# A change to a kernel

A Trainium2 kernel in Tile. Each change is traced through the code before it is run; then its result is given, and at the end why.

## The inputs

From the reference program:

~~~python
D_MODEL = 1024
BATCH = 1
SEQ = 512
DEPTH = 1
DEC_BATCH = 8
DEC_SEQ = 4
PAST_LEN = 512
PAGE_SIZE = 128
HEAD_DIM = 64
N_ATTN_HEADS = D_MODEL // (2 * HEAD_DIM)
N_GDN_HEADS = D_MODEL // (2 * HEAD_DIM)
ATTN_WIDTH = N_ATTN_HEADS * HEAD_DIM
GDN_WIDTH = N_GDN_HEADS * HEAD_DIM
DILATED_PATTERNS = ((128, 1), (512, 4), (2048, 16))
MAX_WINDOW = 2048
T5_BUCKETS = 32
T5_MAX_EXACT = T5_BUCKETS // 2
T5_MAX_DIST = MAX_WINDOW
CONV_WIDTH = 4
GDN_CHUNK = 64
D_FF = 2816
IN_COLS = 3 * ATTN_WIDTH + 3 * GDN_WIDTH + GDN_WIDTH + 2 * N_GDN_HEADS
LN_EPS = 1e-5
RMS_EPS = 1e-6
kernel_name = 'hymba_dilated_gdn_macaron_deepnorm_step'
~~~

The reference program's inputs, by name, type and shape:

~~~text
x_prompt: float32 [1, 512, 1024]
x_sample: float32 [8, 4, 1024]
cache_attn_k: float32 [1, 8, 512, 8, 64]
cache_attn_v: float32 [1, 8, 512, 8, 64]
state_gdn: float32 [1, 8, 8, 64, 64]
state_conv: float32 [1, 8, 3, 1536]
rel_bias: float32 [32, 8]
ln1_g: float32 [1, 1024]
ln1_b: float32 [1, 1024]
ffn1_w_gate: float32 [1, 1024, 2816]
ffn1_w_up: float32 [1, 1024, 2816]
ffn1_w_down: float32 [1, 2816, 1024]
w_in: float32 [1, 1024, 3600]
w_out: float32 [1, 1024, 1024]
gdn_conv_w: float32 [1, 4, 1536]
gdn_a_log: float32 [1, 8]
gdn_dt_bias: float32 [1, 8]
gdn_norm_w: float32 [1, 64]
ln2_g: float32 [1, 1024]
ln2_b: float32 [1, 1024]
ffn2_w_gate: float32 [1, 1024, 2816]
ffn2_w_up: float32 [1, 1024, 2816]
ffn2_w_down: float32 [1, 2816, 1024]
ln3_g: float32 [1, 1024]
ln3_b: float32 [1, 1024]
~~~

## The kernel

This version passes the check below. Parts that the changes do not touch are left out, as marked.

~~~python
import math
from contextlib import ExitStack
import numpy as np
import concourse.bass as bass
import concourse.tile as tile
from concourse import mybir
from concourse._compat import with_exitstack
from concourse.tile_scheduler_rust import get_on_chip_tiles_read_by_instruction as tiles_read
from concourse.tile_scheduler_rust import get_on_chip_tiles_written_by_instruction as tiles_written
F32 = mybir.dt.float32
F32R = mybir.dt.float32r
I32 = mybir.dt.int32
AF = mybir.ActivationFunctionType
ALU = mybir.AluOpType
AX = mybir.AxisListType
PSUM = bass.MemoryType.PSUM
DRAM = bass.MemoryType.DRAM
D = 1024
SEQ = 512
NB = 8
NT = 4
TOK = SEQ + NB * NT
HT = TOK // 2
H = 8
E = 64
FF = 2816
PARTS = ((0, 4), (4, 4), (8, 4), (12, 4), (16, 6))
LEAD_Q = 7
W = 512
HALVES = ((0, 256), (256, 288))
TILES = (((0, 128), (128, 128)), ((256, 128), (384, 128), (512, 32)))
NEG = -1.0e30
SLOTS = 63
LIGHT = 0.95
DF = 1.42
VL = 644
def constants():
# ... lines 38 to 51 left out
    four = lambda a: np.tile(f(a), (4, 1))
# ... lines 53 to 71 left out
def bucket_rows():
    d = 515 - np.arange(VL)
    n = np.maximum(d, 0)
    nf = np.maximum(n, 1).astype(np.float32)
    large = 16 + (np.log(nf / np.float32(16)) / np.float32(math.log(2048 / 16)) * np.float32(16)).astype(np.int32)
    bucket = np.where(n < 16, n, np.minimum(large, 31))
    c = (d <= 128).astype(np.int32) + ((d % 4 == 0) & (d <= 512)) + (d % 16 == 0)
    c = np.where(d < 0, 0, c)
    r = np.zeros((33, VL), np.float32)
    r[bucket, np.arange(VL)] = 1
    r[32] = np.where(c > 0, np.log(np.maximum(c, 1).astype(np.float32)), np.float32(NEG))
    return r
CONST, OFFS = constants()
BUCKET = bucket_rows()
class Weave:
    def __init__(self, banks, make, slots):
        self.free = [(0.0, i, tag) for tag, n in banks.items() for i in range(n)]
        self.make, self.slots, self.tags, self.got = make, slots, {}, []
        self.clock, self.posted, self.lanes, self.now, self.light = {}, {}, [], 0.0, 0.0
    def post(self, key):
        self.posted[key] = self.now
    def add(self, *gens, first=False):
        for g in gens:
            lane = [g, self.now, None]
            self.lanes.insert(0 if first else len(self.lanes), lane)
            self.step(lane, None)
    def bank(self):
        i, tag = self.got.pop()
        b = self.make(tag)
        self.tags[id(b)] = i, tag, b
        return b
    def step(self, lane, sent):
        self.now = lane[1]
        try:
            lane[2] = lane[0].send(sent)
        except StopIteration:
            lane[2] = None
# ... lines 109 to 176 left out
def trunk(ctx, tc, slots, x_prompt, x_sample, cache_k, cache_v, state_gdn, state_conv, rel_bias,
# ... lines 178 to 181 left out
    V, S, PE, GP, SY = nc.vector, nc.scalar, nc.tensor, nc.gpsimd, nc.sync
    alpha = 2.0 ** 0.25
    cp = ctx.enter_context(tc.tile_pool(name="cp", bufs=1))
    wp = ctx.enter_context(tc.tile_pool(name="wp", bufs=4))
    gp = ctx.enter_context(tc.tile_pool(name="gp", bufs=1))
    sp = ctx.enter_context(tc.tile_pool(name="sp", bufs=2))
    ps = ctx.enter_context(tc.tile_pool(name="ps", bufs=1, space=PSUM))
    dp = ctx.enter_context(tc.tile_pool(name="dp", bufs=1, space=DRAM))
    named = []
    def G(cols=TOK, dt=F32):
        tag = f"g{slots[len(named)]}" if slots else "g"
        t = gp.tile([128, TOK], dt, name="g", tag=tag, bufs=1 if slots else SLOTS)
        named.append(t.name)
        return t[:, :cols]
    def after(x, y):
        tc.add_manual_dep(x.ins, y.ins.name,
                          mybir.DependencyInfo(mybir.DependencyClass.NoSync, mybir.DependencyReason.DATA),
                          reason="issue order")
        return x
    turn = {"A": 0, "B": 0}
    in_bank, before = {}, {}
    def BK(tag="B"):
        if tag in turn:
            turn[tag] += 1
            tag += str(turn[tag] % 4)
        t = ps.tile([128, 512], F32, name="bank", tag=tag)
        before[t.name], in_bank[tag] = in_bank.get(tag), t.name
        return t
    scanned, wrote, readers = [0], {}, {}
    def scan():
        new = [i for b in nc.cur_f.blocks for i in b.instructions]
        for i in new[scanned[0]:]:
            for t in tiles_read(i):
                readers.setdefault(t.name, []).append(i)
            for t in tiles_written(i):
                wrote[t.name], readers[t.name] = i, []
        scanned[0] = len(new)
    def together(steps):
# ... lines 220 to 247 left out
        for n, w in need.items():
            if n not in mine and w.engine != first.ins.engine:
                tc.add_manual_dep(first.ins, n, mybir.DependencyInfo(mybir.DependencyClass.Sync, mybir.DependencyReason.DATA),
                                  reason="starts with the others")
    def small(cols, name, parts=128, bufs=2):
        return sp.tile([128, cols], F32, name=name, tag=name, bufs=bufs)[:parts]
    def dram(ap, offset, dims):
        return bass.AP(tensor=ap.tensor, offset=ap.offset + offset, ap=dims)
    last_mm = [None]
    def mm(out, l, r, start=True, stop=True, again=False):
        return PE.matmul(out, l, r, start=start, stop=stop, skip_group_check=again)
    def split(h, l, f, pool=False):
        S.copy(h, f)
        (GP if pool else V).tensor_tensor(l, f, h.bitcast(F32), op=ALU.subtract)
    cst = cp.tile([128, CONST.shape[1]], F32, name="cst")
    SY.dma_start(cst[:, :128], consts_in[:, :128])
    def C(name):
        o, n = OFFS[name]
        return cst[:, o:o + n]
    idt = C("ident")
    zero, bank = G(128), BK()
# ... lines 269 to 271 left out
    VU = cp.tile([128, 4, 512], F32, name="vu")
    fill = []
    def pull():
        while fill:
            try:
                return next(fill[0])
            except StopIteration:
                fill.pop(0)
    XF = [G(TOK) for _ in range(8)]
    XQ = {}
    X = []
    def xq(k, hf):
        return tuple(XQ[part, hf, k // 2][:, k % 2 * HT:k % 2 * HT + HT] for part in range(2))
    def put_x(k, hf, src=None):
        for part in range(2):
            if (part, hf, k // 2) not in XQ:
                XQ[part, hf, k // 2] = G(TOK, F32R)
        split(*xq(k, hf), XF[k][:, HT * hf:HT * hf + HT] if src is None else src)
    def load_x(hf, between=None):
        xt = {}
        for kk in range(2):
            if kk and between:
                between()
            for t0, n in TILES[hf]:
                t = xt[kk, t0] = G(512)
                src = x_prompt[0, t0:t0 + n] if t0 < SEQ else x_sample.rearrange("b t d -> (b t) d")
                SY.dma_start(t[:n], src[:, kk * 512:kk * 512 + 512])
        return xt
    def turn_x(hf, xt):
        h0, hn = HALVES[hf]
        for k in range(8):
            pt = BK()
            for t0, n in TILES[hf]:
                PE.transpose(pt[:, t0 - h0:t0 - h0 + n], xt[k // 4, t0][:n, (k % 4) * 128:(k % 4) * 128 + 128], idt[:n, :n])
            if hf:
                put_x(k, 1, pt[:, HT - h0:hn])
            (S.copy if k % 2 else V.tensor_copy)(XF[k][:, h0:h0 + hn], pt[:, :hn])
            if not hf:
                put_x(k, 0)
    gb = cp.tile([128, 4, 8], F32, name="gb")
    cw = cp.tile([128, 4, 12], F32, name="cw")
    nw = cp.tile([128, 1], F32, name="nw")
    hd = cp.tile([128, 2, 8], F32, name="hd")
    wba = G(256).rearrange("p (k m) -> p k m", k=8)
    rb = cp.tile([33, 8], F32, name="rb")
    bvec = dp.tile([8, VL], F32, name="bvec")
    brep = dp.tile([8, 128, VL], F32, name="brep")
    srow = dp.tile([32, 516], F32, name="srow")
    XS = [G(384).rearrange("p (c n) -> p c n", c=6) for _ in range(2)]
    def xs(c):
        return XS[c // 6][:, c % 6]
    def prepare():
# ... lines 324 to 334 left out
        for hp in range(2):
# ... lines 336 to 342 left out
        for q in range(2):
# ... lines 344 to 346 left out
            yield
            pb = BK()
            mm(pb[:8, :322], rb, oh[:33])
            bs = G(322)
            V.tensor_copy(bs[:8], pb[:8, :322])
            SY.dma_start(bvec[:, q * 322:q * 322 + 322], bs[:8])
        for h in range(8):
# ... lines 354 to 367 left out
    def WB(i):
        return wp.tile([128, 8, 256], F32, name=f"wf{i % 2}", bufs=1)
    def load_w(i, w, k0, nk, m0):
        f = WB(i)[:, :nk]
        load_cols(f, w, k0, m0)
        return f
    def load_cols(f, w, k0, m0):
        nk, nm = f.shape[1:]
        return SY.dma_start(f, w[k0 * 128:(k0 + nk) * 128, m0:m0 + nm].rearrange("(k p) m -> p k m", p=128))
    def halve(f, mi, pool=False):
        nk = f.shape[1]
        h = wp.tile([128, 8, 128], F32R, name="wh")[:, :nk]
        l = wp.tile([128, 8, 128], F32R, name="wl")[:, :nk]
        split(h, l, f[:, :, mi * 128:mi * 128 + 128], pool)
        return [(h[:, k], l[:, k]) for k in range(nk)]
# ... lines 383 to 397 left out
    def product(out, ws, rh, rl):
        n = len(ws)
        for k, (wh, wl) in enumerate(ws):
            mm(out, wh, rh(k), k == 0, False)
            mm(out, wh, rl(k), False, False)
            last_mm[0] = mm(out, wl, rh(k), False, k == n - 1)
    def rsqrt(out, x, scratch, steps=3, pool=False):
# ... lines 405 to 407 left out
        V.tensor_scalar(y.bitcast(I32), x.bitcast(I32), 1, None, op0=ALU.arith_shift_right)
        V.tensor_scalar(y.bitcast(I32), y.bitcast(I32), -1, 0x5F3759DF, op0=ALU.mult, op1=ALU.add)
        for it in range(steps):
            o = out if it == steps - 1 else y
            if pool:
                GP.tensor_tensor(a, y, y, op=ALU.mult)
# ... lines 414 to 420 left out
    class Norm:
        def __init__(self, R, hf, eps):
            self.R, self.hf, self.eps = R, hf, eps
            self.tiles = TILES[hf]
            self.banks, self.psum = {}, {}
            self.st = [small(18, "lnst", bufs=6).rearrange("p (a b) -> p a b", a=3) for _ in self.tiles]
        def stats(self, g, take=None):
            k0, k1 = ((0, 4), (4, 7), (7, 8))[g]
            for i, (t0, n) in enumerate(self.tiles):
                w0 = min(t0, TOK - 128)
                if k0 % 4 == 0:
                    self.banks[i, k0 // 4], self.psum[i] = G(512), take.pop(0) if take else BK("B")
                x, pt = self.banks[i, k0 // 4], self.psum[i]
                for k in range(k0, k1):
                    PE.transpose(pt[:, k % 4 * 128:k % 4 * 128 + 128], self.R[k][:, w0:w0 + 128], idt)
                cols = slice(k0 % 4 * 128, k0 % 4 * 128 + (k1 - k0) * 128)
                S.copy(x[:, cols], pt[:, cols])
                V.bn_stats(self.st[i][:, g], x[:, cols])
        def aggregate(self):
            n = len(self.tiles)
            mv = self.mv = small(12, "lnmv").rearrange("p (a b) -> p a b", a=4)
            for i in range(n):
                V.bn_aggr(mv[:, :2, i], self.st[i])
            V.tensor_scalar(mv[:, 3, :n], mv[:, 0, :n], -1.0, None, op0=ALU.mult)
        def scale(self):
            n = len(self.tiles)
            mv = self.mv
            V.tensor_scalar(mv[:, 1, :n], mv[:, 1, :n], self.eps, None, op0=ALU.add)
            rsqrt(mv[:, 2, :n], mv[:, 1, :n], "ln")
        def finish(self):
            n = len(self.tiles)
            self.aggregate()
            self.scale()
            V.tensor_mul(self.mv[:, 3, :n], self.mv[:, 3, :n], self.mv[:, 2, :n])
        def rows(self, i):
            t0, n = self.tiles[i]
            lo = t0 - min(t0, TOK - 128)
            return slice(lo, lo + n)
# ... lines 459 to 532 left out
        at = lambda i, part, k: t[i][part][k // 2][:, k % 2 * HT:k % 2 * HT + HT]
        return [lambda k, i=i: (at(i, 0, k), at(i, 1, k)) for i in range(4)]
    def ffn(wg, wu, wd, norm, load_first, pool):
        R = XF
        hid = [None] * 22
        T = []
        silus = {}
        ring, nbuf, sets = [], [2], [0]
        def quarter(src):
            if not ring:
                h, l = (wp.tile([128, 8, 128], F32R, name=x) for x in ("wh", "wl"))
                ring.extend(((h[:, 4:], l[:, 4:]), (h[:, :4], l[:, :4])))
            h, l = ring.pop()
            split(h, l, src)
            return [(h[:, k], l[:, k]) for k in range(4)]
        def product4(out, ws, xs_, start, stop=True):
            for k, (wh, wl) in enumerate(ws):
                xh, xl = xs_(k)
                i = mm(out, wh, xh, start and k == 0, False, again=not start)
                if k == 0 and last_mm[0] is not None:
                    after(i, last_mm[0])
                mm(out, wh, xl, False, False, again=not start)
                last_mm[0] = mm(out, wl, xh, False, stop and k == 3, again=not start)
        class First:
            def load(self):
                self.f = load_first()
            def prep(self):
                self.ws = [tuple(halve(f, mi, pool) for f in self.f) for mi in range(2)]
                yield
# ... lines 562 to 581 left out
        class Pair:
            def __init__(self, w, c, gate):
                self.w, self.c, self.gate = w, c, gate
            def load(self):
                self.f = load_w(nbuf[0], self.w, 0, 8, self.c * 128)
                nbuf[0] += 1
            def prep(self):
                f = self.f
                a11, a12, a21, a22 = f[:, :4, :128], f[:, 4:, :128], f[:, :4, 128:], f[:, 4:, 128:]
                s1, s2, s4 = (VU[:, i].rearrange("p (k m) -> p k m", m=128) for i in range(3))
                V.tensor_add(s1, a21, a22)
                V.tensor_sub(s2, s1, a11)
                GP.tensor_tensor(a21, a11, a21, op=ALU.subtract)
                GP.tensor_tensor(s4, a12, s2, op=ALU.subtract)
                self.p = {}
                for i, src in ((1, a11), (6, s2), (5, s1), (7, a21), (2, a12), (3, s4), (4, a22)):
                    self.p[i] = quarter(src)
                    yield
            def run(self):
# ... lines 601 to 612 left out
                times(1, a, True)
                S.copy(p1, a)
                yield
                times(6, b, True)
# ... lines 617 to 649 left out
        def add(o, hf, part, pd):
            r = R[o][:, HT * hf:HT * hf + HT]
            if part == 0:
                V.scalar_tensor_tensor(r, r, 2 * alpha, pd, op0=ALU.mult, op1=ALU.add)
            else:
                V.tensor_add(r, pd, r)
        def hid_of(c0, hf):
            return lambda k: tuple(h[:, HT * hf:HT * hf + HT] for h in hid[c0 + k])
        class Down:
            def __init__(self, part, o):
                self.part, self.o = part, o
            def load(self):
                self.f = [G(512).rearrange("p (k m) -> p k m", k=4) for _ in range(2)]
                for i, f in enumerate(self.f):
                    load_cols(f, wd, PARTS[self.part][0], (self.o + i) * 128)
            def prep(self):
                self.ws = []
                for f in self.f:
                    self.ws.append(quarter(f))
                    yield
            def run(self):
                sets[0] += 1
                for mi in range(2):
                    for hf in range(2):
                        pd = BK("AB"[sets[0] % 2])[:, :HT]
                        product4(pd, self.ws[mi], hid_of(PARTS[self.part][0], hf), True)
                        add(self.o + mi, hf, self.part, pd)
                    yield
        last = len(PARTS) - 1
        stages, waiting = [], []
        for part, (c0, nc_) in enumerate(PARTS):
            for c in range(c0, c0 + nc_, 2):
                for s in (Pair(wg, c, True), Pair(wu, c, False)) if c else (First(),):
                    stages.append(s)
# ... lines 684 to 691 left out
        def preps():
            for n, st in enumerate(stages[1:], 1):
                while loaded[0] < min(n + 2, len(stages) - 1):
                    loaded[0] += 1
                    stages[loaded[0]].load()
                for _ in st.prep():
                    yield
# ... lines 699 to 707 left out
        for o in range(0, 8, 2):
            c0, nc_ = PARTS[last]
            f = load_w(o // 2, wd, c0, nc_, o * 128)
            ws += [halve(f, mi) for mi in range(2)] if o < 4 else halve_pair(f)
        def one(w, o, hf):
            h0, hn = HALVES[hf]
            hs = hid[PARTS[last][0]:]
            pd = BK("A")[:, :hn]
            product(pd, w, lambda k: hs[k][0][:, h0:h0 + hn], lambda k: hs[k][1][:, h0:h0 + hn])
            V.tensor_add(R[o][:, h0:h0 + hn], pd, R[o][:, h0:h0 + hn])
# ... lines 718 to 726 left out
        def steps():
            turn_x(0, xb)
            yield
            yield from prepare()
# ... lines 731 to 733 left out
    x1d = dp.tile([128, 8, TOK], F32, name="x1d")
    def norm1(R, hf):
        if not x1:
            x1.extend((G(TOK, F32R), G(TOK, F32R)) for _ in range(8))
        return layernorm(R, hf, 0, 4e-5, x1, x1d)
# ... lines 739 to 741 left out
    win = w_in[0]
    def evac(eng, out, src):
        if eng == "ACT":
            return S.copy(out, src)
        return V.tensor_copy(out, src)
    raws = G(256)
    halves, KD, KG, YK, QT, IN, ZG, QA, KA, VA, VT, WT = ({} for _ in range(12))
    def use(first, c0):
        def put(mi, hf, bank):
            c = first[0], first[1] + mi
            halves[c, hf] = bank
            wv.post(("half", c, hf))
        return c0, put
    blocks = [use(("c", 4 * i + 2 * j), 1536 + 512 * i + 256 * j) for j, i in ((0, 0), (0, 1), (1, 0), (1, 1), (0, 2), (1, 2))]
    blocks += [use((kind, 2 * j), {"z": 3072, "v": 1024, "q": 0, "k": 512}[kind] + 256 * j)
               for kind, j in (("z", 0), ("z", 1), ("v", 0), ("v", 1), ("q", 0), ("k", 0), ("q", 1), ("k", 1))]
    NBLK = len(blocks)
    LEAD = 1
    wsp = {}
    def weights():
        for n, (c0, _) in enumerate(blocks):
            if n > 1:
                yield "DMA", 2.9
            f = load_w(n if n < 2 else 0, win, 0, 8, c0)
            for mi in range(2):
                if n > LEAD:
                    yield "wait", ("gemm", n - 1 - LEAD, mi)
                h = wp.tile([128, 8, 128], F32R, name="wh")
                l = wp.tile([128, 8, 128], F32R, name="wl")
                fm = f[:, :, mi * 128:mi * 128 + 128]
                yield "ACT", 0.95
                S.copy(h, fm)
                yield "DVE", 1.14
                V.tensor_sub(l, fm, h.bitcast(F32))
# ... lines 776 to 823 left out
    EX = [None]
    def conv(c):
        order = (1, 0) if c % 4 < 2 and c < 8 else (0, 1)
        for hf in order:
# ... lines 828 to 832 left out
            yield "ACT", 0.36 + 0.14 * hf, [bank]
            i = S.copy(xp[:, 3 + 256 * hf:259 + 256 * hf], bank[:, :256])
            if hf:
                S.copy(xs(c)[:, 24:56].rearrange("p (t b) -> p t b", t=4), bank[:, 256:288].rearrange("p (b t) -> p t b", t=4))
                GP.tensor_copy(xs(c)[:, 56:59], xp[:, 512:515])
            if hf == order[0]:
# ... lines 839 to 861 left out
        if c < 8:
            KD[c - 4] = G(512)
        evac(e, KD[c - 4] if c < 8 else VU[:, c - 8], pt)
        wv.post(("raw", c))
        if c > 7:
# ... lines 867 to 910 left out
    bas = cp.tile([128, 5, 2, 8], F32, name="bas")
    beta = cp.tile([128, 5, 8], F32, name="beta")
    gg = cp.tile([128, 5, 8], F32, name="gg")
    ea = cp.tile([128, 8], F32, name="ea")
    gs = cp.tile([32, 8], F32, name="gs")
    bs, ec, ed = (cp.tile([128, 2], F32, name=n) for n in ("bs", "ec", "ed"))
    egc = cp.tile([128, 4, 8], F32, name="egc")
    egs = cp.tile([128, 4, 8], F32, name="egs")
    egd = cp.tile([128, 4, 8], F32, name="egd")
    egl = cp.tile([128, 2, 4, 4], F32, name="egl")
    fk, fe, kn1, rq, rq2, sq0 = (cp.tile([128, 4, 8], F32, name=n) for n in ("fk", "fe", "kn1", "rq", "rq2", "sq0"))
    def gates():
# ... lines 923 to 925 left out
        for hf, (h0, hn) in enumerate(HALVES):
# ... lines 927 to 935 left out
            yield "ACT", 0.36, [p]
            S.copy(bac[:, h0:h0 + hn], p[:, :hn])
        yield "PE", 0.3, 1
        p = wv.bank()
# ... lines 940 to 952 left out
        S.activation(beta, bb, AF.Exp, scale=-1.0)
        S.activation(t2, t2, AF.Exp, scale=-1.0)
        yield "DVE", 0.7
        V.tensor_scalar(t2, t2, 1.0, None, op0=ALU.add)
        V.tensor_scalar(beta, beta, 1.0, None, op0=ALU.add)
# ... lines 958 to 960 left out
        for j in range(4):
            S.copy(bs[32 * j:32 * j + 32], beta[96:128, 4, 2 * j:2 * j + 2])
        yield "DVE", 0.3
        V.scalar_tensor_tensor(t1, t1, 0.0, t2, op0=ALU.max, op1=ALU.add)
# ... lines 965 to 970 left out
        for pp in range(2):
            r = slice(64 * pp, 64 * pp + 64)
            for hp in range(2):
                mm(pe[pp][64 * hp:64 * hp + 64, :16], C("ones")[r, r],
                   gg[r, :4].rearrange("p u (j t) -> p u j t", t=2)[:, :, :, hp])
        pv = p[:, :96].rearrange("p (i u h) -> p i u h", i=3, u=4)
        yield "DVE", 0.3
        gc = small(32, "gc").rearrange("p (u h) -> p u h", u=4)
        V.tensor_copy(gc, pv[:, 0])
        V.tensor_sub(gc, pv[:, 2], gc)
        S.copy(gs, gg[96:128, 4])
        yield "PE", 0.2
        for i, m in enumerate(("incl4", "ones4")):
# ... lines 984 to 988 left out
        yield "ACT", 1.5, [p] + pe
        S.activation(egc, pv[:, 0], AF.Exp)
        S.activation(egs, pv[:, 1], AF.Exp)
        S.activation(egd, gc, AF.Exp)
        for pp in range(2):
# ... lines 994 to 1016 left out
        yield "G", -1
    def decay(j):
        yield "G", 2
        e = yield "DVE|POOL", 0.8
        rg = G(512)
        hs = slice(2 * j, 2 * j + 2)
        (V if e == "DVE" else GP).tensor_tensor(v4(rg), C("incl")[:, None, None, :].to_broadcast([128, 4, 2, 64]),
                                                b64(gg[:, :4, hs]), op=ALU.mult)
        yield "PE", 0.85, 1
        pd = wv.bank()
        mm(pd, C("later"), rg)
        yield "ACT", 0.48, [pd]
        em = EM[j] = G(512)
        EX[0] = S.activation(em, pd, AF.Exp)
        wv.post(("exp", j))
        e = yield "DVE|POOL", 0.8
        (V if e == "DVE" else GP).tensor_tensor(v4(em), v4(em), C("incl")[:, None, None, :].to_broadcast([128, 4, 2, 64]),
                                                op=ALU.mult)
        wv.post(("decay", j))
        yield "G", -1
    EM, SD = {}, {}
    A21 = [G(512) for _ in range(2)]
    svd = dp.tile([2, 2, 4, 4, 2, 32, 32], F32, name="svd")
    xd = dp.tile([2, 2, 4, 4, 2, 32, 32], F32, name="xd")
    xtd = dp.tile([2, 2, 4, 4, 2, 32, 32], F32, name="xtd")
    def b64(ap):
        return ap[:, :, :, None].to_broadcast([128, 4, 2, 64])
    def v4(ap):
        return ap.rearrange("p (u t d) -> p u t d", u=4, t=2)
    def pair(j):
        yield "wait", ("raw", 4 + j)
        yield "G", 4
        q, k = QT[j], YK[j]
        hs = slice(2 * j, 2 * j + 2)
        yield "ACT", 0.55
        sq = G(512)
        S.activation(sq, KD[j], AF.Square)
        yield "DVE", 0.7
        ss = small(8, "dss")
        V.tensor_reduce(ss, v4(sq), axis=AX.X, op=ALU.add)
        V.tensor_scalar(ss, ss, 1e-6, None, op0=ALU.add)
        rr = small(8, "drr")
        yield "POOL", 3.3
# ... lines 1060 to 1069 left out
        e = yield "DVE|POOL", 0.8
        (V if e == "DVE" else GP).tensor_tensor(v4(em), v4(em), b64(f), op=ALU.mult)
        yield "PE", 2.0, 2
        pa = [wv.bank(), wv.bank()]
        for u in range(4):
            for p2 in range(2):
                for hp in range(2):
                    c0 = u * 128 + p2 * 64
                    l = k[64 * hp:64 * hp + 64, c0:c0 + 64]
                    o = pa[hp][64 * p2:64 * p2 + 64]
                    mm(o[:, u * 64:u * 64 + 64], l, l)
                    mm(o[:, 256 + u * 64:256 + u * 64 + 64], l, q[64 * hp:64 * hp + 64, c0:c0 + 64])
        at, it = G(512), G(512)
        pv = [pa[hp].rearrange("p (a u c) -> p a u c", a=2, u=4) for hp in range(2)]
        for hp in range(2):
            yield "DVE", 0.35
            V.tensor_tensor(v4(at)[:, :, hp], pv[hp][:, 0], v4(em)[:, :, hp], op=ALU.mult)
        for hp in range(2):
            yield "DVE", 0.35, [pa[hp]]
            V.tensor_tensor(v4(it)[:, :, hp], pv[hp][:, 1], v4(em)[:, :, hp], op=ALU.mult)
        IN[j] = it
        av = at.rearrange("p (n c) -> p n c", n=8)
        for p2 in range(2):
            for hf in range(2):
                r0 = 64 * p2 + 32 * hf
                SY.dma_start(svd[p2, hf, j].rearrange("u t s c -> s (u t) c"), av[r0:r0 + 32, :, 32 * hf:32 * hf + 32])
        for p2 in range(2):
            r = slice(64 * p2, 64 * p2 + 32)
            GP.tensor_copy(A21[j // 2][r, (j % 2) * 256:(j % 2) * 256 + 256].rearrange("p (n c) -> p n c", n=8),
                           av[r, :, 32:64])
        yield "T", 2.5
        yield "G", -5
        wv.post(("pair", j))
    def query_norms():
        for j in range(4):
            yield "wait", ("pair", j)
        for j in range(4):
            yield "G", 1
            yield "ACT", 0.55
            sq = G(512)
            S.activation(sq, QT[j], AF.Square)
            yield "PE", 0.43, 1
            pt = wv.bank()
# ... lines 1113 to 1115 left out
            ss = small(8, "qss")
            V.tensor_reduce(ss, v4(pt), axis=AX.X, op=ALU.add)
            for p2 in range(2):
                V.tensor_scalar(sq0[64 - 64 * p2:128 - 64 * p2, :, 2 * j:2 * j + 2],
                                ss[64 * p2:64 * p2 + 64].rearrange("p (u t) -> p u t", u=4), 1e-6, None, op0=ALU.add)
            yield "G", -1
        yield "POOL", 3.5
        flat = lambda a: a.rearrange("p u h -> p (u h)")
        rsqrt(flat(rq), flat(sq0), "q", pool=True)
        GP.tensor_tensor(rq2, rq, rq, op=ALU.mult)
        GP.tensor_scalar(rq, rq, E ** -0.5, None, op0=ALU.mult)
        wv.post("query norms")
    def scale(j):
        hs = slice(2 * j, 2 * j + 2)
        yield "wait", ("norms", j)
        for a, c, b, out in ((KD, 4, egc, KG), (VU, 8, kn1, None), (KD, 4, fe, None)):
            yield "wait", ("raw", c + j)
            if out is not None:
                yield "G", 1
                out[j] = G(512)
            yield "POOL", 1.05
            x = VU[:, j] if c == 8 else a[j]
            GP.tensor_tensor(v4(x if out is None else out[j]), v4(x), b64(b[:, :, hs]), op=ALU.mult)
        wv.post(("scaled", j))
    def inverse():
        for j in range(4):
            yield "wait", ("pair", j)
        sx = WB(1).rearrange("p a b -> p (a b)")
        sa = sx[:, :1024].rearrange("p (s c) -> p s c", s=32)
        xx = sx[:, 1024:].rearrange("p (c x) -> p c x", c=32)
        i = SY.dma_start(sa, svd.rearrange("a b j u t s c -> (a b j u t) s c"))
        after(GP.memset(xx, 0.0), i)
        GP.memset(sx[:, 1024:].rearrange("p n -> p n")[:, 0:1024:33], 1.0)
        yield "T", 3.0
        for s in range(31):
            n, m = 31 - s, s + 1
            yield "DVE", 0.25 + n * m * 0.002
            tmp = small(288, "tmp", bufs=4)[:, :n * m].rearrange("p (c x) -> p c x", c=n)
            V.tensor_tensor(tmp, sa[:, s, s + 1:, None].to_broadcast([128, n, m]),
                            xx[:, s:s + 1, :m].to_broadcast([128, n, m]), op=ALU.mult)
            V.tensor_tensor(xx[:, s + 1:, :m], xx[:, s + 1:, :m], tmp, op=ALU.subtract)
        SY.dma_start(xd.rearrange("a b j u t c x -> (a b j u t) c x"), xx)
        yield "DVE", 1.1
        V.tensor_copy(sa, xx.rearrange("p c x -> p x c"))
        SY.dma_start(xtd.rearrange("a b j u t x c -> (a b j u t) x c"), sa)
        yield "T", 2.5
        wv.post("inverse")
    XI = {}
# ... lines 1164 to 1172 left out
        for p2 in range(2):
# ... lines 1174 to 1186 left out
    def solve(j):
# ... lines 1188 to 1194 left out
        py = wv.bank()
# ... lines 1196 to 1203 left out
        for p2 in range(2):
# ... lines 1205 to 1213 left out
        for p2 in range(2):
# ... lines 1215 to 1218 left out
        for u in range(4):
            for hp in range(2):
                c0 = u * 128 + hp * 64
                for p2 in range(2):
                    r = slice(64 * p2, 64 * p2 + 64)
                    mm(pu[r, c0:c0 + 64], tt[r, c0:c0 + 64], VU[r, j, c0:c0 + 64])
        yield "ACT", 0.8, [pu]
        S.copy(VU[:, j], pu)
        yield "PE", 1.3, 2
        pw = [wv.bank(), wv.bank()]
        for u in range(4):
            for hp in range(2):
                c0 = u * 128 + hp * 64
                for p2 in range(2):
                    r = slice(64 * p2, 64 * p2 + 64)
                    mm(pw[p2][64 * hp:64 * hp + 64, u * 64:u * 64 + 64], KG[j][r, c0:c0 + 64], tt[r, c0:c0 + 64])
        w4 = WT[j].rearrange("p (u a c) -> p u a c", u=4, a=2)
        for p2 in range(2):
            yield "ACT", 0.35, [pw[p2]]
            S.copy(w4[:, :, p2], pw[p2][:, :256].rearrange("p (u c) -> p u c", u=4))
        wv.post(("solved", j))
        yield "G", -1
# ... lines 1241 to 1258 left out
    HH = [None] * 8
    HL = [None] * 8
    def recurrence():
# ... lines 1262 to 1264 left out
        ST = sp.tile([128, 4, 64], F32, name="state", bufs=2)
        V.memset(ST, 0.0)
        for u in range(4):
            ou = G(512)
            ov = ou.rearrange("p (j t e) -> p j t e", j=4, t=2)
            for p2 in range(2):
                i = 2 * u + p2
                r = slice(64 * p2, 64 * p2 + 64)
                ro = slice(64 - 64 * p2, 128 - 64 * p2)
                yield "PE", 1.4, 2
                pb = [wv.bank(), wv.bank()]
                for w, rows in ((WT, r), (QT, ro)):
                    for j in range(4):
                        for hp in range(2):
                            rh = slice(64 * hp, 64 * hp + 64)
                            mm(pb[hp][rows, j * 64:j * 64 + 64], w[j][rh, i * 64:i * 64 + 64], ST[rh, j])
                sn = sp.tile([128, 4, 64], F32, name="state", bufs=2)
                GP.tensor_tensor(sn, ST, egl[:, p2, u, :, None].to_broadcast([128, 4, 64]), op=ALU.mult)
                vn = G(512)
                vv = vn.rearrange("p (j t e) -> p j t e", j=4, t=2)
                yield "DVE", 0.7
                for hp in range(2):
                    V.tensor_tensor(vv[r, :, hp], VU[r, :, u * 128 + hp * 64:u * 128 + hp * 64 + 64], pb[hp][r, :256].rearrange("p (j e) -> p j e", j=4),
                                    op=ALU.subtract)
                yield "PE", 0.7, 2
                pk, pi = wv.bank(), wv.bank()
                for j in range(4):
                    for hp in range(2):
                        c0 = u * 128 + hp * 64
                        mm(pk[64 * hp:64 * hp + 64, j * 64:j * 64 + 64], KD[j][r, c0:c0 + 64], vv[r, j, hp])
                yield "DVE", 0.35, [pk]
                V.tensor_tensor(sn, pk[:, :256].rearrange("p (j e) -> p j e", j=4), sn, op=ALU.add)
                ST = sn
                wv.add(chunk_out(u, p2, vv, pb, pi, ov), first=True)
        for hp in range(2):
            GP.dma_start(sg_p[0, 0].rearrange("(j t) d e -> t d j e", t=2)[hp], ST[64 * hp:64 * hp + 64])
        yield "T", 6.0
        yield "G", -15
    def chunk_out(u, p2, vv, pb, pi, ov):
        r = slice(64 * p2, 64 * p2 + 64)
        ro = slice(64 - 64 * p2, 128 - 64 * p2)
        ou = ov.rearrange("p j t e -> p (j t e)")
        yield "PE", 0.7
        for j in range(4):
            for hp in range(2):
                c0 = u * 128 + hp * 64
                mm(pi[ro, (2 * j + hp) * 64:(2 * j + hp) * 64 + 64], IN[j][r, c0:c0 + 64], vv[r, j, hp])
        for hp in range(2):
            yield "DVE", 0.35, [pb[hp]]
            V.tensor_tensor(ov[ro, :, hp], pb[hp][ro, :256].rearrange("p (j e) -> p j e", j=4),
                            egs[ro, u, :].rearrange("p (j t) -> p j t", t=2)[:, :, hp, None].to_broadcast([64, 4, 64]),
                            op=ALU.mult)
        yield "DVE", 0.65, [pi]
        V.tensor_tensor(ou[ro], pi[ro], ou[ro], op=ALU.add)
        if p2 == 0:
            return
        yield "ACT", 0.55
        sq = G(512)
        S.activation(sq, ou, AF.Square)
        yield "DVE", 1.6
        ss = small(8, "oss")
        V.tensor_reduce(ss, sq.rearrange("p (h e) -> p h e", h=8), axis=AX.X, op=ALU.add)
        yield "wait", "query norms"
        V.tensor_mul(ss, ss, rq2[:, u])
        V.tensor_scalar(ss, ss, 1.0 / E ** 2, 1e-6, op0=ALU.mult, op1=ALU.add)
        rr = small(8, "orr")
        rsqrt(rr, ss, "d")
        V.tensor_mul(rr, rr, rq[:, u])
        for j in range(4):
            yield "wait", ("z", j)
        yield "POOL", 1.05
        GP.tensor_tensor(ou.rearrange("p (h e) -> p h e", h=8), ou.rearrange("p (h e) -> p h e", h=8),
                         rr[:, :, None].to_broadcast([128, 8, 64]), op=ALU.mult)
        yield "PE", 0.43, 1
        pt = wv.bank()
        for j in range(4):
            PE.transpose(pt[:, j * 128:j * 128 + 128], ou[:, j * 128:j * 128 + 128], idt)
        for j in range(4):
            yield ("DVE", 0.4) if j < 3 else ("DVE", 0.4, [pt])
            for a in range(2):
                z = ZG[j][:, u * 128 + 64 * a:u * 128 + 64 * a + 64]
                V.tensor_tensor(z, pt[:, j * 128 + 64 - 64 * a:j * 128 + 128 - 64 * a], z, op=ALU.mult)
        wv.post(("delta", u))
    def delta_sample():
# ... lines 1349 to 1358 left out
        for w in wx:
            GP.memset(w, 0.0)
        def place(eng, kind, a, b2, hp, src):
            n0 = 16 * a + 4 * b2
            copy = eng.copy if eng is S else eng.tensor_copy
            o = wx[2 * kind + a][64 * b2:64 * b2 + 64, :, hp]
            for c in range(2):
                n = slice(n0 + 8 * c, n0 + 8 * c + 4)
                copy(o[:, c, :, n], src[:, :, n])
        one, two_, three = G(512), G(512), G(512)
        sq = one[:, :256]
# ... lines 1370 to 1373 left out
        two = C("ones")[:, 0:128:64]
        for i in range(2):
            tr = mm(pn[:, 2 * i:2 * i + 2], sq[:, i * 128:i * 128 + 128], two)
        for hp in range(2):
# ... lines 1378 to 1399 left out
        for hp in range(2):
            yield "DVE", 0.2, [pa[hp]]
            V.tensor_tensor(ai[:, :, hp], pa[hp][:, :64].rearrange("p (a c) -> p a c", a=2), em[:, :, hp], op=ALU.mult)
        x = y
        for it in range(3):
            yield "PE", 0.45, 1
            px = wv.bank()
# ... lines 1407 to 1410 left out
            yield "DVE", 0.4, [px]
            t = (one[:, 256:], one[:, :256], two_[:, 256:])[it].rearrange("p (t w) -> p t w", t=2)
            V.tensor_tensor(t, y, px[:, :256].rearrange("p (t w) -> p t w", t=2), op=ALU.subtract)
            x = t
# ... lines 1415 to 1417 left out
            (V if e == "DVE" else GP).tensor_copy(dup[:, :, b2], x[:, :, 64:])
# ... lines 1419 to 1425 left out
        for hp in range(2):
# ... lines 1427 to 1441 left out
        for kind in range(2):
            for hp in range(2):
                c0 = (2 * kind + hp) * 64
                for bp in range(4):
                    for j in range(4):
                        mm(p1[32 * j:32 * j + 32, c0:c0 + 64], wx[2 * kind + bp // 2][:, bp % 2, hp, j], sts[bp][:, 2 * j + hp],
                           bp == 0, bp == 3)
        vn, o = three[:, 256:384], three[:, 384:]
# ... lines 1450 to 1453 left out
        yield "PE", 0.25, 1
        pi = wv.bank()
        for hp in range(2):
            for j in range(4):
                r = slice(32 * j, 32 * j + 32)
                mm(pi[r, hp * 64:hp * 64 + 64], ai[r, 0, hp], vn[r, hp * 64:hp * 64 + 64])
        yield "DVE", 0.25, [pi]
        V.tensor_tensor(o, pi[:, :128], o, op=ALU.add)
        yield "ACT", 0.25
        sq = one[:, :128]
# ... lines 1464 to 1466 left out
        V.tensor_reduce(s2, hd_(sq), axis=AX.X, op=ALU.add)
# ... lines 1468 to 1472 left out
        V.tensor_tensor(hd_(o), hd_(o), bc(r2), op=ALU.mult)
# ... lines 1474 to 1484 left out
    def split_delta():
# ... lines 1486 to 1490 left out
        for hf, (h0, hn) in enumerate(HALVES):
            yield "wait", ("delta", 1 + 2 * hf)
            for j in range(4):
                hh, hl, z = (a[:, h0:h0 + hn] for a in (HH[4 + j], HL[4 + j], ZG[j]))
                yield "ACT", 0.35
                S.copy(hh, z)
                yield "DVE", 0.35
                V.tensor_sub(hl, z, hh.bitcast(F32))
        yield "G", -4
        wv.post("delta heads")
    def state_sample(kd, vn, sts):
# ... lines 1502 to 1517 left out
            (V if e == "DVE" else GP).tensor_tensor(vm, vn[:, None, :].to_broadcast([128, 4, 128]),
                                                    C("ofb")[:, 4 * a:4 * a + 4, None].to_broadcast([128, 4, 128]), op=ALU.mult)
            vms.append(vm)
        for j in range(4):
            r = slice(32 * j, 32 * j + 32)
            yield "PE", 0.9, 1
            pk = wv.bank()
            for bp in range(4):
                for hp in range(2):
                    for b2 in range(2):
                        c0 = (2 * bp + hp) * 64
                        mm(pk[64 * b2:64 * b2 + 64, c0:c0 + 64], kd[r, hp * 64:hp * 64 + 64],
                           vms[bp // 2][r, 2 * (bp % 2) + b2, hp * 64:hp * 64 + 64])
            for bp in range(4):
                yield ("DVE", 0.25) if bp < 3 else ("DVE", 0.25, [pk])
                sj = sts[bp][:, 2 * j:2 * j + 2]
                V.tensor_tensor(sj, pk[:, 128 * bp:128 * bp + 128].rearrange("p (t e) -> p t e", t=2), sj, op=ALU.add)
        for b in range(8):
            GP.dma_start(sg_s[0, b].rearrange("h d e -> d h e"), sts[b // 2][64 * (b % 2):64 * (b % 2) + 64])
# ... lines 1537 to 1558 left out
    PTS = {}
    BIAS = {}
# ... lines 1561 to 1615 left out
    def values():
        yield "wait", "values"
        yield "wait", ("q", 0)
        for ph, qs in enumerate(((3, 2), (1, 0))):
            for j in range(4):
# ... lines 1621 to 1638 left out
                yield "ACT", 0.35
                S.copy(HH[j][:, cols], po[:, cols])
                yield "DVE", 0.35, [po]
                V.tensor_sub(HL[j][:, cols], po[:, cols], HH[j][:, cols].bitcast(F32))
            wv.post(("prompt", ph))
    KT = {}
# ... lines 1645 to 1664 left out
    VC = {}
# ... lines 1666 to 1679 left out
    def sample(g, qb_):
# ... lines 1681 to 1710 left out
        S.activation(lg, lg, AF.Exp, bias=st[:, 1:2], accum_out=st[:, 2:3])
# ... lines 1712 to 1719 left out
        pt, p2 = wv.bank(), wv.bank()
# ... lines 1721 to 1724 left out
        yield "ACT", 0.55, [pt]
        S.copy(ptt, pt)
        yield "DVE", 0.2, [p2]
        V.tensor_copy(pnt, p2[:, :128])
# ... lines 1729 to 1757 left out
        for hp in range(2):
            r = slice(64 * hp, 64 * hp + 64)
            S.copy(hv[r], pt[r, :128].rearrange("p (b j s t) -> p s j b t", b=4, j=4, s=2)[:, hp])
        for j in range(4):
            yield "wait", ("heads", j)
# ... lines 1763 to 1767 left out
    kn = cp.tile([128, 4, 32], F32, name="kn")
    sb = G(516)
    def sample_bias():
        yield "T", 20.0
        for b in range(4):
            after(SY.dma_start(sb[32 * b:32 * b + 32], srow), last_mm[0])
# ... lines 1774 to 1795 left out
    R, WO = [], {}
    def out_weights():
        yield "wait", "projected"
        for part in (1, 0):
            for q in range(2):
# ... lines 1801 to 1804 left out
                for i in range(2):
# ... lines 1806 to 1808 left out
                    h, l = (wp.tile([128, 8, 128], F32R, name=n).rearrange("p (k a) m -> p k (a m)", a=2) for n in ("wh", "wl"))
                    yield "ACT", 0.95
                    S.copy(h, f[:, :, 256 * i:256 * i + 256])
                    yield "DVE", 1.14
                    V.tensor_sub(l, f[:, :, 256 * i:256 * i + 256], h.bitcast(F32))
# ... lines 1814 to 1816 left out
    def residuals():
        yield "wait", "delta heads"
        yield "G", 8
        for k in range(8):
            yield "DMA", 0.78
            R.append(G(TOK))
            after(SY.dma_start(R[k], x1d[:, k]), last_mm[0])
            wv.post(("R", k))
# ... lines 1825 to 1846 left out
    def out_one(o, hf, p, parts=range(2)):
        h0, hn = HALVES[hf]
        for part in parts:
            for k in range(2 * part, 2 * part + 2):
                wh, wl = WO[0, o][k]
                xh, xl = (a[k][:, h0:h0 + hn] for a in (HH, HL))
                mm(p[:, :hn], wh, xh, k == 0, False)
                mm(p[:, :hn], wh, xl, False, False)
                last_mm[0] = mm(p[:, :hn], wl, xh, False, k == 3)
    def out_add(o, hf, p):
        h0, hn = HALVES[hf]
        r = R[o][:, h0:h0 + hn]
        V.tensor_add(r, p[:, :hn], r)
# ... lines 1860 to 1952 left out
_INS = ["x_prompt", "x_sample", "cache_attn_k", "cache_attn_v", "state_gdn", "state_conv", "rel_bias",
# ... lines 1954 to 1956 left out
_OUTS = [(1, SEQ, D), (NB, NT, D), (1, 1, SEQ, H, E), (1, 1, SEQ, H, E), (1, 1, H, E, E), (1, 1, 3, 3 * W),
         (1, NB, NT, H, E), (1, NB, NT, H, E), (1, NB, H, E, E), (1, NB, 3, 3 * W)]
def program(arrays, slots=None):
    import concourse.bacc as bacc
    nc = bacc.Bacc("TRN2", target_bir_lowering=False, num_devices=1)
    args = [nc.dram_tensor(f"in_{name}", a.shape, mybir.dt.from_np(a.dtype), kind="ExternalInput").ap()
            for name, a in arrays.items()]
    for i, shape in enumerate(_OUTS):
        args.append(nc.dram_tensor(f"out_{i}", shape, F32, kind="ExternalOutput").ap())
    with tile.TileContext(nc, schedule_with_timeline_sim=True) as tc:
        trunk(tc, slots, *args)
    return nc
def kernel(**inputs):
    from concourse.bass_utils import run_bass_kernel_spmd
    arrays = {name: np.ascontiguousarray(inputs[name]) for name in _INS}
    arrays.update(const_masks=CONST, const_buckets=BUCKET)
    try:
        program(arrays)
    except Slots as e:
        slots = e.args[0]
    nc = program(arrays, slots)
    r = run_bass_kernel_spmd(nc, [{f"in_{name}": a for name, a in arrays.items()}], core_ids=[0])
    return tuple(r.results[0][f"out_{i}"] for i in range(len(_OUTS)))
~~~

## The check

Each version is built for the chip and then run in the instruction-level simulator with its race detector on. The run must end, and the outputs must be finite and agree with the reference within bounds. A version can fail by a data race, a semaphore race, a deadlock, NaN or inf, wrong values, a read of memory that it has not written, or a refusal by the build. The simulator fills memory that was never written with NaN and refuses most reads of bytes that still belong to an earlier tile. Tile gives a tile its slot at its first write; tiles of one tag take their slots in the order in which the code first writes them, while other ready work may be reordered; a deadlock over slots is found when the kernel is built.

## Change 1, to the kernel above

~~~diff
--- before.py
+++ after.py
@@ -1035,6 +1035,17 @@
         wv.post(("decay", j))
         yield "G", -1
     EM, SD = {}, {}
+    KX, IX = {}, {}
+    def exchange(to, j, src):
+        if j % 2 == 0:
+            to[j // 2] = G(512)
+        x = to[j // 2][:, j % 2 * 256:j % 2 * 256 + 256].rearrange("p (u c) -> p u c", u=4)
+        for p2 in range(2):
+            S.copy(x[64 - 64 * p2:128 - 64 * p2], v4(src)[64 * p2:64 * p2 + 64, :, 1])
+    def chunk_of(own, exchanged, j, hp, u, p2):
+        if hp:
+            return exchanged[j // 2][64 - 64 * p2:128 - 64 * p2, j % 2 * 256 + u * 64:j % 2 * 256 + u * 64 + 64]
+        return own[j][64 * p2:64 * p2 + 64, u * 128:u * 128 + 64]
     A21 = [G(512) for _ in range(2)]
     svd = dp.tile([2, 2, 4, 4, 2, 32, 32], F32, name="svd")
     xd = dp.tile([2, 2, 4, 4, 2, 32, 32], F32, name="xd")
@@ -1088,6 +1099,10 @@
             yield "DVE", 0.35, [pa[hp]]
             V.tensor_tensor(v4(it)[:, :, hp], pv[hp][:, 1], v4(em)[:, :, hp], op=ALU.mult)
         IN[j] = it
+        if j % 2 == 0:
+            yield "G", 1
+        yield "ACT", 0.6
+        exchange(IX, j, it)
         av = at.rearrange("p (n c) -> p n c", n=8)
         for p2 in range(2):
             for hf in range(2):
@@ -1136,6 +1151,10 @@
             yield "POOL", 1.05
             x = VU[:, j] if c == 8 else a[j]
             GP.tensor_tensor(v4(x if out is None else out[j]), v4(x), b64(b[:, :, hs]), op=ALU.mult)
+        if j % 2 == 0:
+            yield "G", 1
+        yield "ACT", 0.6
+        exchange(KX, j, KD[j])
         wv.post(("scaled", j))
     def inverse():
         for j in range(4):
@@ -1284,14 +1303,13 @@
                 vv = vn.rearrange("p (j t e) -> p j t e", j=4, t=2)
                 yield "DVE", 0.7
                 for hp in range(2):
-                    V.tensor_tensor(vv[r, :, hp], VU[r, :, u * 128 + hp * 64:u * 128 + hp * 64 + 64], pb[hp][r, :256].rearrange("p (j e) -> p j e", j=4),
+                    V.tensor_tensor(vv[(r, ro)[hp], :, hp], VU[r, :, u * 128 + hp * 64:u * 128 + hp * 64 + 64], pb[hp][r, :256].rearrange("p (j e) -> p j e", j=4),
                                     op=ALU.subtract)
-                yield "PE", 0.7, 2
+                yield "PE", 0.45, 2
                 pk, pi = wv.bank(), wv.bank()
                 for j in range(4):
                     for hp in range(2):
-                        c0 = u * 128 + hp * 64
-                        mm(pk[64 * hp:64 * hp + 64, j * 64:j * 64 + 64], KD[j][r, c0:c0 + 64], vv[r, j, hp])
+                        mm(pk[64 * hp:64 * hp + 64, j * 64:j * 64 + 64], chunk_of(KD, KX, j, hp, u, p2), vv[(r, ro)[hp], j, hp])
                 yield "DVE", 0.35, [pk]
                 V.tensor_tensor(sn, pk[:, :256].rearrange("p (j e) -> p j e", j=4), sn, op=ALU.add)
                 ST = sn
@@ -1299,23 +1317,24 @@
         for hp in range(2):
             GP.dma_start(sg_p[0, 0].rearrange("(j t) d e -> t d j e", t=2)[hp], ST[64 * hp:64 * hp + 64])
         yield "T", 6.0
-        yield "G", -15
+        yield "G", -19
     def chunk_out(u, p2, vv, pb, pi, ov):
         r = slice(64 * p2, 64 * p2 + 64)
         ro = slice(64 - 64 * p2, 128 - 64 * p2)
         ou = ov.rearrange("p j t e -> p (j t e)")
-        yield "PE", 0.7
+        yield "PE", 0.45
         for j in range(4):
             for hp in range(2):
-                c0 = u * 128 + hp * 64
-                mm(pi[ro, (2 * j + hp) * 64:(2 * j + hp) * 64 + 64], IN[j][r, c0:c0 + 64], vv[r, j, hp])
+                mm(pi[(ro, r)[hp], (2 * j + hp) * 64:(2 * j + hp) * 64 + 64], chunk_of(IN, IX, j, hp, u, p2), vv[(r, ro)[hp], j, hp])
         for hp in range(2):
             yield "DVE", 0.35, [pb[hp]]
             V.tensor_tensor(ov[ro, :, hp], pb[hp][ro, :256].rearrange("p (j e) -> p j e", j=4),
                             egs[ro, u, :].rearrange("p (j t) -> p j t", t=2)[:, :, hp, None].to_broadcast([64, 4, 64]),
                             op=ALU.mult)
-        yield "DVE", 0.65, [pi]
-        V.tensor_tensor(ou[ro], pi[ro], ou[ro], op=ALU.add)
+        yield "DVE", 0.75, [pi]
+        pv = pi.rearrange("p (j t e) -> p j t e", j=4, t=2)
+        for hp in range(2):
+            V.tensor_tensor(ov[ro, :, hp], pv[(ro, r)[hp], :, hp], ov[ro, :, hp], op=ALU.add)
         if p2 == 0:
             return
         yield "ACT", 0.55
~~~

### Trace

1. The hunks in order.
 - New dicts `KX`, `IX`; `exchange` copies the t=1 half of a [128,512] G tile into a packed tile with the 64-row halves swapped; `chunk_of` selects the operand. One G tile serves each pair of j.
 - `pair`: `yield "G", 1` for even j, an ACT slot, `exchange(IX, j, it)`.
 - `scale`: the same for `KX` from `KD[j]`, before `wv.post(("scaled", j))`.
 - `recurrence`: `vv` for hp=1 is stored in rows `ro`; the `pk` matmuls take `chunk_of(KD, KX, ...)`.
 - The final release goes from `"G", -15` to `"G", -19`.
 - `chunk_out`: `pi` for hp=1 goes to rows `r`; the single add becomes two.

2. Column indices of the exchange. `v4(src)[64 * p2:64 * p2 + 64, :, 1]` has t=1, so for u it covers columns u*128+64 to u*128+128, shape [64,4,64]. That is the old `c0 = u * 128 + hp * 64` at hp=1. The destination is columns `j%2*256 + u*64`. First trip j=0, u=0: source 64..127 to x 0..63. Middle j=1, u=2: source 320..383 to 384..447. Last j=3, u=3: source 448..511 to tile 1 columns 448..511. `chunk_of` reads `j % 2 * 256 + u * 64`, so j=3, u=3 reads 448..511. The columns correspond.

3. Rows of the exchange. p2=0: source rows 0..63 land in 64..127. p2=1: source rows 64..127 land in 0..63. `chunk_of` for hp=1 reads `64 - 64 * p2:128 - 64 * p2`, which is 64..127 for p2=0 and 0..63 for p2=1. Those hold chunk p2's own rows, moved. Both p2 trips and both parities of j together fill all 128x512 elements, so no byte is read before a write.

4. Does `vv` follow? The subtract writes `vv[(r, ro)[hp], :, hp]` from `VU[r, :, ...]` and `pb[hp][r, ...]`. The matmuls read `vv[(r, ro)[hp], j, hp]`, in both `recurrence` and `chunk_out`. For p2=0, hp=1 the stationary operand is KX rows 64..127 and the moving operand is vv rows 64..127. For p2=1, hp=1 both are 0..63. For hp=0 both are `r`. Contraction rows match pairwise in all four cases, and the unwritten quarters of `vn` are never read.

5. The result in `pk`. Output rows remain `64 * hp`, columns `j * 64`, and the sum over the chunk's 64 positions has the same terms. `sn` therefore keeps its layout, and the last `ST` goes to `sg_p` unchanged.

6. The result in `pi`. hp=0 writes rows `ro`, hp=1 writes rows `r`, at columns (2j+hp)*64. The adds read `pv[(ro, r)[hp], :, hp]`, with pv as "p (j t e)", i.e. columns j*128+hp*64. p2=0, hp=1, j=3: written rows 0..63, columns 448..511; read rows 0..63, t=1, j=3, the same columns. The output goes to `ov[ro, :, hp]`, where the egs product for the same hp was written just before. The old add read all of `pi[ro]`; its hp=1 columns now hold nothing, and no line reads them there.

7. Are the DVE operands legal? In the hp=1 add, in0 is PSUM at `r` while in1 is SBUF at `ro`, a start difference of 64. The Trainium skill, VectorE page, states the back end's refusal and the hang condition for two SBUF inputs in different quadrants; here just one input is SBUF and one is PSUM. The limit of one PSUM tensor input also holds. The subtract has one SBUF and one PSUM input at the same `r`, with output rows shifted by 64; a 64-row shift of output also stands in the `sq0[64 - 64 * p2:...]` write. The ACT copies start at 0 or 64 with 64 rows.

8. Can two row tiles collide in one bank? In `pk`, p2=0: hp=0 uses array rows 0..63 and output partitions 0..63; hp=1 uses rows 64..127 and output 64..127. p2=1 swaps the rows only. In `pi` the output is `ro` from `r`, and `r` from `ro`. So each quadrant of a bank receives one row tile for the whole life of the bank. The Trainium skill, PSUM page, quotes AWS's rule in terms of the bank, but its measured error between different row tiles is in one bank x quadrant. The printed `solve` lines `mm(pu[r, c0:c0 + 64], tt[r, ...], VU[r, ...])` also put two row tiles into disjoint quadrants of one bank and are accepted in the passing version. That makes a refusal unlikely.

9. Accumulation bits. Each matmul is a single group with start and stop. A start clears bits but not data, so earlier columns survive the next j. The hp=1 group touches other quadrants than hp=0. No sum can be lost here.

10. Who writes `KX` and `IX`, and when? In `scale`, the loop ends with `(KD, 4, fe, None)`, which multiplies `KD[j]` in place; the exchange follows it, so KX holds the scaled keys that `recurrence` used to read. In `pair`, both `v4(it)[:, :, hp]` writes precede the exchange. Ordering across engines is by Tile's tracked dependencies. `recurrence` needs `WT` and `VU` from `solve`, whose matmuls use the `KG` and `VU` that `scale` makes; the wait lines at the heads of `solve` and `recurrence` are left out. Since KX is filled before the "scaled" post, anything held by that post sees it.

11. Could an odd j run before its even partner, so that `to[j // 2]` is missing? `to[0]` is made only when j=0 passes its `"G", 1`. `raw` posts follow the block order c=4,5 then 6,7, and the even lane enters no later by that order. An even lane stalled on G while the odd one proceeds would give a missing key at build time. The Weave's budget rule and the lane starts lie in left-out lines, so the question cannot be closed; it stays as a residual risk.

12. Does the G accounting balance? Four takes are added: IX for j=0 and 2, KX for j=0 and 2. The release grows by 4, from 15 to 19, and sits after the last chunk is issued. Each tile's lifetime runs to its last tracked reader, and the first write comes at the first `S.copy` after `G(512)`. Whether 63 slots hold the peak with four more depends on unseen lines; the takes are made before allocation, so the Weave accounts for them.

13. Banks and neighbours. `pk` and `pi` still number two, and `[pk]`, `[pi]` are still released after their reads: both adds stand under the one `yield "DVE", 0.75, [pi]`. The extra ACT copies add no wait of their own and change no semaphore by hand. No block with waits is removed.

14. Weighing. Arithmetic, rows, columns, operand legality and bank use all agree. The riskiest new access is `pv[(ro, r)[hp], :, hp]` against `ov[ro, :, hp]`; it is closed by the matmul line writing `pi[(ro, r)[hp], ...]` at the same rows. Remaining risks, ranked, are the order of odd and even lanes or slot space at build time, then a stricter bank rule for row tiles. The forecast is that the version passes.

Verdict before the run: it passes the check (chance of passing: 80 in 100).

### Result

The version passed the check. It also gave the right result on a Trainium2 chip.

## Why change 1 passed

A near version failed with a data race:

~~~text
PsumBankConflict: PSUM bank conflict (core 0): PE WRITE(bank_7802) and the earlier PE WRITE(bank_7802) both use PSUM bank 5, partitions 64-95, and nothing orders them: the earlier instruction is PE instruction #4830 and engine PE is only synchronized with PE instructions through #4792. PSUM collision: two Tensor Engine matmuls from different row tiles (stationary operands at SBUF partitions 0 and 64, tiling mode 64x64) write the same PSUM bank quadrant (partitions 64-127 and 64-127) without ordering. The PE array runs different row tiles of one tiling mode concurrently; on trn2 this is NRT error 1004 (PSUM_COLLISION) at 4 or more fp32 columns per matmul and silently wrong sums at 1-2 columns [cut]
~~~

From that version to this one:

~~~diff
--- before.py
+++ after.py
@@ -1326,5 +1326,5 @@
         for j in range(4):
             for hp in range(2):
-                mm(pi[ro, (2 * j + hp) * 64:(2 * j + hp) * 64 + 64], chunk_of(IN, IX, j, hp, u, p2), vv[(r, ro)[hp], j, hp])
+                mm(pi[(ro, r)[hp], (2 * j + hp) * 64:(2 * j + hp) * 64 + 64], chunk_of(IN, IX, j, hp, u, p2), vv[(r, ro)[hp], j, hp])
         for hp in range(2):
             yield "DVE", 0.35, [pb[hp]]
@@ -1332,6 +1332,8 @@
                             egs[ro, u, :].rearrange("p (j t) -> p j t", t=2)[:, :, hp, None].to_broadcast([64, 4, 64]),
                             op=ALU.mult)
-        yield "DVE", 0.65, [pi]
-        V.tensor_tensor(ou[ro], pi[ro], ou[ro], op=ALU.add)
+        yield "DVE", 0.75, [pi]
+        pv = pi.rearrange("p (j t e) -> p j t e", j=4, t=2)
+        for hp in range(2):
+            V.tensor_tensor(ov[ro, :, hp], pv[(ro, r)[hp], :, hp], ov[ro, :, hp], op=ALU.add)
         if p2 == 0:
             return
~~~

The easiest place to break is the bank `pi` in `chunk_out`. Before the change, both `hp` matmuls took `IN[j][r, ...]` and wrote `pi[ro, ...]`, so a single row tile fed those partitions. `chunk_of` now gives `hp=1` a stationary operand in rows `ro`, so the two `hp` values are different row tiles.

The near version kept `pi[ro, ...]` for both. At `p2=0`, `ro` is 64 to 127, and the stationary operands start at 0 and 64. Those are the message's "stationary operands at SBUF partitions 0 and 64" on partitions 64-127. Its instruction #4830 is likely one of these matmuls; the message does not quote the line. Disjoint columns did not help.

`pi[(ro, r)[hp], ...]` sends `hp=1` to rows `r`, so each quadrant has one row tile. `pk` already separates them with `64 * hp`. The adds then read `pv[(ro, r)[hp], :, hp]`, exactly the rows and columns written.

The rule, from the message and from the PSUM page's measurement, is that unordered TensorE writes from different row tiles of one tiling mode must not share a bank and quadrant. AWS's sentence on that page names the whole bank, which is stricter; this version gave the right result on the chip with two row tiles in different quadrants of one bank.

The trace in hindsight. The forecast was right. Step 8 decided it: it set row tiles against output quadrants for `pk` and `pi` and found one row tile per quadrant. Step 6 matched the shifted rows with the adds. 

Steps 11 and 12 rested on left-out lines: lane order, and whether 63 slots hold four more tiles. The pass settles both for this build, since a missing key or a lack of space would have stopped it. Step 8 closed AWS's bank wording partly on `solve`, a passing neighbour; the chip result supports the quadrant reading here.

To carry over. When a change moves one of several matmuls that share a PSUM bank to other contraction rows, list the stationary start partition against the output quadrants for each of them, and check that the evacuation reads the moved rows.
